# A change to a kernel

A Trainium2 kernel in raw Bass. Each change is traced through the code before it is run; then its result is given, and at the end why.

## The inputs

From the reference program:

~~~python
D_MODEL = 1024
BATCH = 1
SEQ = 512
DEPTH = 2
N_META = 16
HG_HEADS = 8
HG_KDIM = 128
HG_VDIM = 128
HG_WIDTH = HG_HEADS * HG_VDIM
HG_QK_WIDTH = HG_HEADS * HG_KDIM
CHUNK = 16
AT_HEADS = 8
AT_HEAD_DIM = 64
AT_WIDTH = AT_HEADS * 2 * AT_HEAD_DIM
MIX_WIDTH = HG_WIDTH + AT_WIDTH
Q_BLOCK = 128
ROPE_THETA = 10000.0
NORM_EPS = 1e-6
F_FLOOR = 1e-30
IN_COLS = (HG_QK_WIDTH, HG_QK_WIDTH, HG_QK_WIDTH, HG_WIDTH, HG_WIDTH,
           AT_WIDTH, AT_WIDTH, AT_WIDTH, AT_WIDTH)
IN_WIDTH = 9216
kernel_name = "hymba_hgrn2_diffattn_encoder"
_drawn_inputs = setup_inputs
def setup_inputs(seed: int = 0) -> dict:
    key = jax.random.key(seed)
    ks = jax.random.split(key, 10)
    f32 = jnp.float32
    return {
        "x": jax.random.normal(ks[0], (BATCH, SEQ, D_MODEL), f32),
        "meta_tokens": jax.random.normal(ks[1], (N_META, D_MODEL), f32),
        "norm_g": 1.0 + 0.02 * jax.random.normal(ks[2], (DEPTH, D_MODEL), f32),
        "w_in": jax.random.normal(ks[3], (DEPTH, D_MODEL, IN_WIDTH), f32) * D_MODEL ** -0.5,
        "hg_lb_logits": jax.random.normal(ks[4], (DEPTH, 2, HG_QK_WIDTH), f32),
        "hg_norm_g": 1.0 + 0.02 * jax.random.normal(ks[5], (DEPTH, HG_VDIM), f32),
        "diff_lambda": 0.1 * jax.random.normal(ks[6], (DEPTH, 4, AT_HEAD_DIM), f32),
        "diff_subln_g": 1.0 + 0.02 * jax.random.normal(ks[7], (DEPTH, 2 * AT_HEAD_DIM), f32),
        "w_out": jax.random.normal(ks[8], (DEPTH, MIX_WIDTH, D_MODEL), f32) * MIX_WIDTH ** -0.5,
        "final_norm_g": 1.0 + 0.02 * jax.random.normal(ks[9], (D_MODEL,), f32),
    }
def setup_inputs(seed=0):
    import zlib
    import numpy as np
    out = dict(_drawn_inputs(seed))
    spreads = {}
    factors = {'hg_norm_g': 4.737, 'diff_subln_g': 6.23, 'final_norm_g': 2.855}
    for name, (base, spread) in spreads.items():
        noise = np.random.default_rng([zlib.crc32(name.encode()), seed]).standard_normal(out[name].shape)
        drawn = base * np.exp(spread * noise) if base else spread * noise
        out[name] = jnp.asarray(drawn.astype(out[name].dtype))
    for name, factor in factors.items():
        out[name] = (out[name] * factor).astype(out[name].dtype)
    return out
~~~

## The kernel

This version passes the check below. Parts that the changes do not touch are left out, as marked.

~~~python
import math
from contextlib import ExitStack
import concourse.bass as bass
import numpy as np
from concourse import mybir
P = 128
DEPTH = 2
D_MODEL = 1024
N_META = 16
SEQ = 512
T = N_META + SEQ
HALF = T // 2
HG_HEADS = 8
AT_HEADS = 8
AT_HEAD_DIM = 64
HEADS = HG_HEADS + AT_HEADS
# ... lines 17 to 22 left out
N_CHUNKS = SEQ // P
HALF_CHUNK = P // 2
N_RAW = 2
N_CUT = 3
BLOCK = 32
N_BLOCKS = P // BLOCK
LEVELS = 8
META_LEVELS = 5
HG_TILES = ("zf", "zb", "q", "v", "g")
AT_TILES = ("aq", "ak", "av", "ag")
LAST = DEPTH - 1
# ... lines 34 to 36 left out
TOTALS_AT = {}
# ... lines 38 to 55 left out
LAYER_UNITS = len(UNITS)
FIRST_UNIT = {c: next(i for i, u in enumerate(UNITS) if u[1] == c and u[0] != "outA") for c in range(HEADS)}
OUT_A_END = max(i for i, u in enumerate(UNITS) if u[0] == "outA") + 1
OUT_B = UNITS.index(("outB", HEADS, 0, HEADS - 1))
# ... lines 60 to 64 left out
WARM_UP = 18
TURN_KEYS = LEVELS + 1
# ... lines 67 to 74 stand in the diff
HG_FEED = (2, 4, 5, 3, 3, 3, 3, 3, 3, 3, 3, 3, 2)
SHORT_FEED = (2, 4, 5, 3, 3, 3, 3, 3, 3, 2, 3, 3, 2)
# ... lines 77 to 83 left out
def stack_steps(l, c):
    last = 2 * query_chunks(l) - 1
    return (TURN_KEYS, TURN_KEYS + 1) if c < HG_HEADS else (last, last + 1)
def low_steps(l, c):
    last = 2 * query_chunks(l) - 1
    return (TURN_KEYS + 1, TURN_KEYS + 2) if c < HG_HEADS else (last + 1, last + 1)
# ... lines 90 to 102 left out
def own_pieces(c):
    first, end = fed_units(c)
# ... lines 105 to 119 left out
def units_after(c, s):
    earlier, now = pieces_by(c, s - 2), pieces_by(c, s - 1)
    last = {i: at for at, (i, k) in enumerate(fed_pieces(c)) if k == pieces_per_unit(c) - 1}
# ... lines 123 to 135 left out
def gated_by(l, what, c):
    at = l * (3 * HG_HEADS + AT_HEADS)
# ... lines 138 to 152 left out
    for i, at in sorted(LANDED.items()):
        while at in taken:
# ... lines 155 to 169 left out
def units_followed(c, s):
    wide = c == HG_HEADS
# ... lines 172 to 190 left out
def encoder_trunk(nc, x_t, w_units, norm_g, lb_logits, hg_gain, lambdas, at_gain, final_g,
# ... lines 192 to 194 left out
    i32 = mybir.dt.int32
# ... lines 196 to 199 left out
    with ctx:
        def sb(name, shape, dt=f32):
            return ctx.enter_context(nc.sbuf_tensor(name, shape, dt))
        def sem(name):
            return ctx.enter_context(nc.semaphore(name))
# ... lines 205 to 207 left out
        mix_hi = sb("mix_hi", [P, 8, T], f32r)
        mix_lo = sb("mix_lo", [P, 8, T], f32r)
# ... lines 210 to 216 stand in the diff
        g_in = sb("g_in", [P, DEPTH, KT])
        g_final = sb("g_final", [P, KT])
# ... lines 219 to 228 left out
        decay = sb("decay", [P, 4, T])
        ops = sb("ops", [P, 2, 4, T])
        qk_dec = sb("qk_dec", [P, 2, 2, T])
# ... lines 232 to 245 stand in the diff
        v_scratch = nc.dram_tensor("v_scratch", (P, N_BLOCKS, N_CHUNKS * BLOCK), f32, kind="Internal").ap()
        v_meta = sb("v_meta", [P, P])
        cols = sb("cols", [P, 2 * N_CHUNKS, P])
        state_f = sb("state_f", [P, N_CHUNKS, P])
        state_b = sb("state_b", [P, N_CHUNKS, P])
# ... lines 251 to 256 stand in the diff
        o_inv = sb("o_inv", [P, N_CHUNKS + 1])
        rows_base = sb("rows_base", [P, N_CHUNKS])
# ... lines 259 to 269 left out
        pair = ctx.enter_context(nc.psum_tensor("pair", [P, 2, 512], f32))
        far = ctx.enter_context(nc.psum_tensor("far", [P, 2, 512], f32))
        main, meta = far[:, 0, :], far[:, 1, :]
# ... lines 273 to 280 left out
        pads_set = sem("pads_set")
# ... lines 282 to 286 left out
        qk_ready = sem("qk_ready")
# ... lines 288 to 302 stand in the diff
        v_turned = sem("v_turned")
        v_ready = sem("v_ready")
# ... lines 305 to 308 left out
        o_done = sem("o_done")
        sq_ready = sem("sq_ready")
        o_taken = sem("o_taken")
# ... lines 312 to 316 left out
        mixed = sem("mixed")
# ... lines 318 to 370 left out
        both = slice(0, HALF)
# ... lines 372 to 386 left out
        def block_half(x, m, half):
            first = 0 if m < N_META else N_META
            return x[:, :, first:T].rearrange("p a (b h m) -> p a b h m", h=2, m=m)[:, :, :, half, :]
        def block_totals(a, m, half):
            n = (T if m <= N_META else SEQ) // m
            skip = 1 if m == N_META else 0
            src = gate_f[:, a, 0:T] if m == 1 else \
# ... lines 394 to 410 left out
        def turned_out(j, half):
            other = 1 - last_unit % 2
            return ((pair[:, 0, :], pair[:, 1, :]), (main[:, :], proj[other][:, 1, :]),
                    (proj[other][:, 0, :], proj[1 - other][:, 0, :]), (pair[:, 0, :], pair[:, 1, :]))[j][half]
        def token_half(b):
            return slice(b * SEQ // 2, (b + 1) * SEQ // 2)
        def h_half(b):
            return slice(N_META + b * SEQ // 2, N_META + (b + 1) * SEQ // 2)
        def halves_of(c, first, m, cols_at, n):
            at = ops[:, c % 2, first, cols_at:cols_at + n]
            return bass.AP(tensor=at.tensor, offset=at.offset,
                           ap=[[8 * T, P], [2 * m, n // (2 * m)], [T + m, 2], [1, m]])
        def moved_halves(c, first, m):
            at = 0 if m < N_META else N_META
            whole = halves_of(c, first, m, at, T - at)
            part, blocks, half, one = whole.ap
            return bass.AP(tensor=whole.tensor, offset=whole.offset, ap=[part, half, blocks, one])
        def own_dots():
            at = dots[:, 0, :]
            return bass.AP(tensor=at.tensor, offset=at.offset, ap=[at.ap[0], [2, T // 2], [T + 1, 2]])
# ... lines 431 to 438 stand in the diff
            n_pairs = (T if m < N_META else SEQ) // (2 * m)
            across = at.ap[1][0]
            start, stride = (skip + 1, across - 1) if first == KF else (across + skip + 1, -across - 1)
            return bass.AP(tensor=at.tensor, offset=at.offset + start,
                           ap=[at.ap[0], [stride, 2], [2, n_pairs], [0, m]])
# ... lines 444 to 447 left out
        def _(sp):
            def stack_other(a):
                sp.wait_ge(stack_lo, 4 * a + 2)
                for comp, rows in enumerate(comps):
                    sp.dma_start(q_stack[comps[1 - comp], comp, :].bitcast(f32), gate_f[rows, 2, :])\
                        .then_inc(stacked, 16)
                sp.wait_ge(stack_hi, 4 * (a + 1))
                for comp, rows in enumerate(comps):
                    sp.dma_start(k_stack[comps[1 - comp], comp, :].bitcast(f32),
                                 k_stack[rows, comp, :].bitcast(f32)).then_inc(stacked, 16)
            def load(u):
# ... lines 459 to 461 left out
                if u == N_RAW:
                    for dst, src in ((ident[:, :], identity), (lb[:, :, :], lb_logits), (g_hg[:, :], hg_gain),
                                     (g_at[:, :], at_gain), (g_final[:, :], final_g),
                                     (lam_in[:, :, :, :], lambdas)):
                        sp.dma_start(dst, src).then_inc(consts_in, 16)
                if u == N_RAW + 1:
                    sp.dma_start(masks[:, :, :], level_masks).then_inc(masks_in, 16)
# ... lines 469 to 490 left out
            def read_values(n):
                sp.wait_ge(v_written, 16 * N_BLOCKS * (n + 1))
                if n > 0:
                    sp.wait_ge(o_taken, n)
# ... lines 495 to 499 left out
            for l in range(DEPTH):
                u = loads_until(u, l * LAYER_STEPS - 1)
                write_values(l * HEADS)
                for c in range(HEADS):
                    for s in range(steps_of(c)):
                        at = HG_STEPS * c + s
                        if s == 1:
                            read_values(l * HEADS + c)
                        if c + 1 < HEADS and at == VALUES_TAKEN[c + 1] + 1:
                            write_values(l * HEADS + c + 1)
                        u = loads_until(u, l * LAYER_STEPS + at)
# ... lines 511 to 517 left out
        def _(pool):
            pool.memset(ones[:, :], 1.0).then_inc(ones_set, 1)
# ... lines 520 to 522 left out
            pool.memset(v_meta[:, :], 0.0).then_inc(pads_set, 1)
            pool.memset(score_meta[:, :], 0.0).then_inc(pads_set, 1)
# ... lines 525 to 531 stand in the diff
                    pool.wait_ge(o_scaled, n)
                pool.tensor_scalar(o_inv[:, :], o_sums[:, :], P * NORM_EPS, None, ALU.add)\
# ... lines 534 to 537 left out
            def cut_mixed(n):
                pool.wait_ge(mix_hi_ready, n + 1)
                ts = tokens(n // HEADS, "outA")
                pool.tensor_tensor(mix_lo[:, n % 8, ts], mixed_t[:, ts],
                                   mix_hi[:, n % 8, ts].bitcast(f32), ALU.subtract)\
# ... lines 543 to 551 left out
        def _(act):
            own = [0]
            first_squares = [0]
            def step(ins):
                own[0] += 1
                ins.then_inc(act_step, 1)
                return own[0]
# ... lines 559 to 624 left out
            def gate(l, i):
# ... lines 626 to 629 left out
                if what in ("zf", "zb"):
                    d = 0 if what == "zf" else 1
                    row = d * HG_HEADS + c
# ... lines 633 to 638 left out
                    act.activation(a, a, ACT.Identity, scale=one_minus_lb[:, l, row:row + 1],
                                   bias=lb[:, l, row:row + 1]).then_inc(gated, 1)
                    act.activation(ops[:, c % 2, (KF, KB)[d], tokens(l, what)], b, ACT.Copy,
                                   scale=one_minus_lb[:, l, row:row + 1]).then_inc(k_scaled, 1)
# ... lines 643 to 648 left out
            def copy_v(n):
                act.wait_ge(v_turned, n + 1)
                act.activation(v_meta[0:N_META, :], meta[0:N_META, 0:P], ACT.Copy).then_inc(v_ready, 1)
            def scale_output(n):
                act.wait_ge(o_inv_ready, n + 1)
                chunks = query_chunks(n // HEADS)
                for j in range(chunks):
                    rows = P if j < N_CHUNKS else N_META
                    ins = act.activation(o_rows[0:rows, j, :], o_rows[0:rows, j, :], ACT.Copy,
                                         scale=o_inv[0:rows, j:j + 1])
                    if j < chunks - 1:
                        step(ins)
# ... lines 661 to 702 stand in the diff
                    act.activation(cols[:, first:4, :],
                                   pair[:, 0, first * P:].rearrange("p (c n) -> p c n", c=4 - first),
                                   ACT.Copy).then_inc(k_ready, 1)
                if s == TURN_KEYS + 1:
                    act.wait_ge(k_turned, 2 * g + 2)
                    step(act.activation(cols[:, 4:7, :],
                                        pair[:, 1, 0:3 * P].rearrange("p (c n) -> p c n", c=3), ACT.Copy))
                    act.activation(cols[0:N_META, 7, :], meta[0:N_META, 0:P], ACT.Copy)\
                        .then_inc(k_ready, 1)
                if s == HG_STEPS - 1:
                    if n > 0:
                        act.wait_ge(o_turned, turned(n))
                    act.wait_ge(o_done, g + 1)
                    chunks = query_chunks(l)
                    ins = act.activation(o_rows[:, 0:N_CHUNKS, :],
                                         main[:, :].rearrange("p (c n) -> p c n", c=4), ACT.Copy)
# ... lines 719 to 721 left out
                    ins.then_inc(o_taken, 1)
                    act.wait_ge(o_taken, n + 1)
# ... lines 724 to 739 left out
            def attend(l, c, s):
# ... lines 741 to 755 left out
                if comp == 0 and 2 <= i < 2 + chunks:
# ... lines 757 to 763 left out
                    act.activation(o_rows[0:rows, j, :], meta[0:rows, 0:P], ACT.Copy, scale=inv)\
                        .then_inc(pv_read if j < chunks - 1 else o_taken, 1)
                    if j < chunks - 1:
                        act.wait_ge(pv_read, before(a, 4, AT_HEADS) + j + 1)
                    else:
                        act.wait_ge(o_taken, n + 1)
# ... lines 770 to 784 left out
            def round_mixed(l, c):
# ... lines 786 to 788 left out
                act.wait_ge(mixed, n + 1)
                ts = tokens(l, "outA")
                act.activation(mix_hi[:, c % 8, ts], mixed_t[:, ts], ACT.Copy).then_inc(mix_hi_ready, 1)
            act.wait_ge(ones_set, 4)
            act.wait_ge(pads_set, 6)
# ... lines 794 to 804 left out
            for l in range(DEPTH):
# ... lines 806 to 810 left out
                for i, what in enumerate(HG_TILES):
                    raise_next(l * LAYER_UNITS + i)
# ... lines 813 to 820 stand in the diff
                        (hgrn if c < HG_HEADS else attend)(l, c, s)
# ... lines 822 to 864 left out
        def _(dve):
            own = [0]
            def step(ins):
                own[0] += 1
                ins.then_inc(dve_step, 1)
                return own[0]
# ... lines 871 to 915 left out
            def cut_low(u):
                dve.wait_ge(hi_cut, u + 1)
                dve.tensor_tensor(w_lo[:, u % N_CUT, :, :], w_raw[:, u % N_RAW, :, :],
                                  w_hi[:, u % N_CUT, :, :].bitcast(f32), ALU.subtract).then_inc(lo_cut, 1)
# ... lines 920 to 946 left out
            def evacuate(l, i):
# ... lines 948 to 956 left out
                if what in ("zf", "zb", "g"):
                    if 2 * g + (what == "g") > 0:
                        dve.wait_ge(k_scaled, 2 * g + (what == "g"))
                    dst = stage[:, use % 2, 1 if what == "g" else 0, :]
                elif what == "ag":
                    dst = stage[:, use % 2, 1, :]
                elif what == "q":
                    if g > 0:
                        dve.wait_ge(dots_ready, 2 * g)
                        dve.wait_ge(qk_ready, (g - 1) * READY + 2)
                    dst = q_raw
                else:
                    if l * HEADS + c > 0:
                        dve.wait_ge(v_turned, l * HEADS + c)
                    dst = v_t[:, :]
                dve.tensor_tensor(rows_of(l, what, dst), grown(l, what, result(t)), rows_of(l, what, rms_inv),
                                  ALU.mult).then_inc(evacuated[t % 2], 1)
            def block_values(l, c):
                t, n = l * LAYER_UNITS + value_unit(c), l * HEADS + c
                dve.wait_ge(evacuated[t % 2], evac_count(t))
                if n > 0:
                    dve.wait_ge(v_written, 16 * N_BLOCKS * n)
# ... lines 979 to 1006 left out
            def follow(l, i):
# ... lines 1008 to 1018 left out
                if what == "outC":
                    for tile in range(EARLY_TILES):
                        first = l * LAYER_UNITS + unit_of(tile)
                        dve.wait_ge(evacuated[first % 2], evac_count(first))
# ... lines 1023 to 1066 left out
            def stack_low(a, i):
                for comp, rows in enumerate(comps):
                    dve.wait_ge(stack_hi, 4 * a + 2 * i + comp + 1)
                    low = gate_f[rows, 2, :] if i == 0 else k_low[rows, comp, :]
# ... lines 1071 to 1103 stand in the diff
                n_pairs = (T - first) // (2 * m)
                out_at = TOTALS_AT[2 * m]
                if lv > 1:
                    after(made["totals"])
                made["totals"] = step(dve.tensor_tensor(
                    totals[:, :, out_at:out_at + n_pairs],
                    block_totals(slice(0, 2), m, 0), block_totals(slice(0, 2), m, 1), ALU.mult))
            def start_operands(l, c):
# ... lines 1112 to 1118 stand in the diff
                t = l * LAYER_UNITS + FIRST_UNIT[c] + 2
                dve.wait_ge(evacuated[t % 2], evac_count(t))
# ... lines 1121 to 1124 left out
                dve.tensor_tensor(own_dots(), k_sum.rearrange("p (b h) -> p b h", h=2),
                                  q_raw.rearrange("p (b h) -> p b h", h=2), ALU.mult).then_inc(dots_ready, 1)
            def face_keys(g, c):
                dve.wait_ge(qk_ready, g * READY + 2)
                part, blocks, half, _ = halves_of(c, KF, 1, 0, T).ap
                keys, queries = halves_of(c, KF, 1, 0, T), halves_of(c, QB, 1, 0, T)
                keys = bass.AP(tensor=keys.tensor, offset=keys.offset, ap=[part, blocks, half])
# ... lines 1132 to 1141 stand in the diff
                    dve.wait_ge(k_copied, g * COPIES + lv - 1)
                    dve.wait_ge(k_widened, g * TURNS + lv - 1)
                    after(made["totals"])
                else:
                    dve.wait_ge(dots_ready, 2 * (g + 1))
                keys = moved_halves(c, KF, m)
                dve.tensor_tensor(keys, keys, facing_totals(m, KF), ALU.mult).then_inc(k_widened, 1)
            def widen_queries(g, c, lv):
# ... lines 1150 to 1153 left out
                queries = moved_halves(c, QB, m)
                dve.tensor_tensor(queries, queries, facing_totals(m, QB), ALU.mult).then_inc(qk_ready, 1)
            def chain_back(l, g):
                dve.wait_ge(kv_done, 2 * g + 1)
                if g > 0:
                    dve.wait_ge(o_done, g)
                w = step(dve.tensor_copy(state_b[:, 3, :], pair[:, 0, 3 * P:4 * P]))
                at = TOTALS_AT[P]
# ... lines 1162 to 1166 left out
            def chain_forward(g):
                dve.wait_ge(kv_done, 2 * g + 2)
                w = step(dve.tensor_copy(state_f[:, 0, :], pair[:, 1, 0:P]))
                at = TOTALS_AT[P]
# ... lines 1171 to 1189 left out
            def gate_main(l, c):
# ... lines 1191 to 1200 left out
                else:
                    ins.then_inc(mixed, 1)
            def gate_meta(l, c):
# ... lines 1204 to 1207 left out
                dve.scalar_tensor_tensor(mixed_t[:, 0:N_META], meta[:, 0:N_META], gain,
                                         gates[:, c % 2, 0:N_META], ALU.mult, ALU.mult).then_inc(mixed, 1)
            def hgrn(l, c, s):
# ... lines 1211 to 1216 left out
                elif s == 1:
# ... lines 1218 to 1220 left out
                elif s <= LEVELS:
                    lv = s - 1
# ... lines 1223 to 1239 stand in the diff
                    chain_back(l, g)
                elif s == TURN_KEYS + 2:
# ... lines 1242 to 1244 left out
            def row_max(a, i, comp):
                rows = P if i < 4 else N_META
                dve.wait_ge(s_done, 2 * before(a, 5, AT_HEADS) + 2 * i + comp + 1)
                dve.tensor_reduce(neg_max[0:rows, i % 2, comp:comp + 1], pair[0:rows, :, both],
# ... lines 1249 to 1360 left out
        def _(pe):
# ... lines 1362 to 1390 left out
            def last_piece(l, tile):
# ... lines 1392 to 1399 left out
                for w, x, p in ((wh, mix_hi, 0), (wh, mix_lo, 1), (wl, mix_hi, 2)):
                    for n, cols_n in enumerate((slice(N_META, T),) if l == LAST else halves):
                        out = last_out(l, tile)[:, n, 0:SEQ if l == LAST else HALF]
# ... lines 1403 to 1408 left out
            def sum_squares(n):
                pe.wait_ge(h_sq_added, (n + 1) * (KT - 2))
                for b, keys in enumerate(halves):
                    pe.matmul(far[:, b, both], ones[:, :], sq[:, keys], start=True, stop=False)
                pe.wait_ge(h_sq, (n + 1) * KT)
                for b, keys in enumerate(halves):
                    ins = pe.matmul(far[:, b, both], ones[:, :], decay[:, (KT - 1) % 4, keys],
                                    start=False, stop=True)
                ins.then_inc(h_sq_summed, 1)
            def warm_up():
# ... lines 1419 to 1425 stand in the diff
                    pe.wait_ge(lo_cut, t + 1)
# ... lines 1427 to 1433 left out
            def sum_squared():
                pe.wait_ge(h_sq_added, (DEPTH + 1) * (KT - 2))
                for j in range(N_CHUNKS):
                    ins = pe.matmul(main[:, j:j + 1], sq[:, chunk(j)], ones[:, 0:1], start=True, stop=True)
# ... lines 1438 to 1446 left out
            def turn_rows(j, halves_now=(0, 1)):
                for half in halves_now:
# ... lines 1449 to 1452 left out
                    if j == 1 and half == 0:
                        pe.wait_ge(base_ready, 1)
                    if j == 2 and half == 0:
                        pe.wait_ge(evacuated[(last_unit - 1) % 2], evac_count(last_unit - 1))
                    if j == 3:
                        pe.wait_ge(out_by_dve if half else out_by_act, 1)
                    for tile in range(4 * half, 4 * half + 4):
                        at = (tile - 4 * half) * P
                        ins = pe.transpose(turned_out(j, half)[:, at:at + P],
                                           gained_out(tile)[:, j * P:(j + 1) * P], ident[:, :])
                    ins.then_inc(out_turned, 1)
            def turn_v(l, c):
                if l == 0 and c == 0:
                    pe.wait_ge(consts_in, 16 * 6)
                t = l * LAYER_UNITS + FIRST_UNIT[c] + (3 if c < HG_HEADS else 2)
                pe.wait_ge(evacuated[t % 2], evac_count(t))
# ... lines 1469 to 1510 stand in the diff
                    ins = pe.transpose(main[:, j * P:(j + 1) * P], o_rows[:, j, :], ident[:, :])
                ins.then_inc(o_turned, 1)
            def turn_meta(n):
                if n // HEADS == LAST:
                    return
                pe.transpose(meta[:, 0:P], o_rows[:, N_CHUNKS, :], ident[:, :])\
                    .then_inc(o_turned, 1)
            def hgrn(l, c, s):
                n, g = l * HEADS + c, l * HG_HEADS + c
                if 3 <= s <= LEVELS:
                    if s == 3:
                        if n > 0:
# ... lines 1523 to 1539 stand in the diff
                    ins.then_inc(k_turned, 1)
                    pe.wait_ge(v_ready, n + 1)
# ... lines 1542 to 1548 stand in the diff
                        .then_inc(k_turned, 1)
                    pe.wait_ge(k_ready, 2 * g + 1)
                    pe.wait_ge(v_landed, 16 * (n + 1))
                    for j in range(first_back(l), N_CHUNKS):
                        ins = pe.matmul(pair[:, 0, j * P:(j + 1) * P], cols[:, j, :], v_main(j),
                                        start=True, stop=True)
                    ins.then_inc(kv_done, 1)
                elif s == TURN_KEYS + 2:
                    pe.wait_ge(k_ready, 2 * g + 2)
                    pe.matmul(pair[:, 1, 0:P], cols[:, 7, :], v_meta[:, :], start=True, stop=True)
                    for j in range(N_CHUNKS - 1):
                        ins = pe.matmul(pair[:, 1, (j + 1) * P:(j + 2) * P], cols[:, 4 + j, :],
# ... lines 1561 to 1564 left out
                elif s == HG_STEPS - 1:
                    pe.wait_ge(states_ready, g + 1)
                    if c > 0:
                        pe.wait_ge(mixed, n)
# ... lines 1569 to 1582 left out
                    ins.then_inc(o_done, 1)
            def attend(l, c, s):
# ... lines 1585 to 1605 left out
                if s == 2:
                    pe.wait_ge(v_ready, n + 1)
# ... lines 1608 to 1619 left out
                if comp == 1 and 1 <= i < 1 + chunks:
                    j = i - 1
                    rows = P if j < 4 else N_META
                    if j == 0:
                        pe.wait_ge(mixed, n)
# ... lines 1625 to 1632 left out
            for l in range(DEPTH):
# ... lines 1634 to 1646 left out
                pe.wait_ge(o_taken, (l + 1) * HEADS)
# ... lines 1648 to 1675 left out
def packed_weights(w_in, w_out):
# ... lines 1677 to 1679 left out
    for l in range(DEPTH):
        for i, (what, c, j, _) in enumerate(UNITS):
            if what == "outC":
                tile = w_out[l][-P:].reshape(P, KT, P).transpose(1, 0, 2).reshape(D_MODEL, P)
            elif what in ("outA", "outB"):
                rows = slice(0, D_MODEL) if what == "outA" else slice(D_MODEL, 2 * D_MODEL)
                tile = w_out[l][rows, j * P:(j + 1) * P]
            else:
                at = group[what] * D_MODEL + (c % HG_HEADS) * P
                tile = w_in[l][:, at:at + P]
# ... lines 1690 to 1693 left out
def constants():
    s, t = np.meshgrid(np.arange(P), np.arange(P), indexing="ij")
# ... lines 1696 to 1701 stand in the diff
    rope = np.empty((P, 2, T), np.float32)
    row = np.arange(P)
    pair = (row % AT_HEAD_DIM) // 2
    rope[:, 0] = np.cos(ang)[pair]
    rope[:, 1] = np.sin(ang)[pair] * np.where(row % 2 == 0, -1.0, 1.0)[:, None]
    return masks, np.eye(P, dtype=np.float32), rope
def kernel(x, meta_tokens, norm_g, w_in, hg_lb_logits, hg_norm_g, diff_lambda, diff_subln_g,
# ... lines 1709 to 1711 left out
    x, meta_tokens, norm_g, w_in, w_out = (np.asarray(a) for a in (x, meta_tokens, norm_g, w_in, w_out))
    hg_lb_logits, hg_norm_g, diff_lambda, diff_subln_g, final_norm_g = (
        np.asarray(a) for a in (hg_lb_logits, hg_norm_g, diff_lambda, diff_subln_g, final_norm_g))
    tokens = np.concatenate([meta_tokens, x[0]], axis=0)
    masks, identity, rope = constants()
# ... lines 1717 to 1738 left out
~~~

## The check

Each version is built for the chip and then run in the instruction-level simulator with its race detector on. The run must end, and the outputs must be finite and agree with the reference within bounds. A version can fail by a data race, a semaphore race, a deadlock, NaN or inf, wrong values, a read of memory that it has not written, or a refusal by the build. The simulator fills memory that was never written with NaN and refuses most reads of bytes that still belong to an earlier tile. The race detector takes semaphore waits and drains, with what follows from them, as order. Queue order serves between TensorE's matmuls and transposes, except in the row-tile case below; on another engine it does not order a compute instruction's write after an earlier compute instruction's read, whatever the distance. It also counts as data races, when nothing orders them, two engines on one PSUM bank and 32-partition quadrant, reads included; two matmuls from different row tiles of one tiling mode into one bank and quadrant; and two Pool instructions in which different Q7 cores both read or both write the same 16 partitions, the cores being counted from each operand's start partition. A wait on an engine's compute instruction covers its earlier compute instructions. Most reads of SBUF or PSUM bytes last written under another tensor's name are refused, padding included.

## Change 1, to the kernel above

~~~diff
--- before.py
+++ after.py
@@ -67,8 +67,11 @@
 HG_STEPS = LEVELS + 5
 KF, KB, QB, QF = range(4)
 TURNS = LEVELS - 1
-PRODUCTS = LEVELS - 2
-NEAR_STEP = 5
+PAIRS = (LEVELS - 2) // 2
+PAIR_STEPS = (4, 6, 8)
+FIRST_READ = 5
+BLENDS = 6
+META_AT = P
 COPIES = LEVELS - 2
 READY = LEVELS + 1
 AT_STEPS = 2 * 6 + 1
@@ -210,7 +213,7 @@
         w_raw = sb("w_raw", [P, N_RAW, KT, P])
         w_hi = sb("w_hi", [P, N_CUT, KT, P], f32r)
         w_lo = sb("w_lo", [P, N_CUT, KT, P], f32r)
-        masks = sb("masks", [P, LEVELS - 1, P], i32)
+        masks = sb("masks", [P, LEVELS - 1, HALF_CHUNK], i32)
         ident = sb("ident", [P, P])
         ones = sb("ones", [P, P])
         cos_sin = sb("cos_sin", [P, 2, T])
@@ -232,14 +235,14 @@
         dots = decay[:, 0:2, :]
         q_raw = qk_dec[:, 1, 0, :]
         k_sum = qk_dec[:, 1, 1, :]
-        k_level = qk_dec[:, 0, :, :]
-        parity = sb("parity", [P, 2, P], f32r)
+        parity = sb("parity", [P, 2, BLOCK])
         q_level = sb("q_level", [P, 2, T])
         q_stack = sb("q_stack", [P, 2, T], f32r)
         k_stack = sb("k_stack", [P, 2, T], f32r)
         k_low = sb("k_low", [P, 2, T], f32r)
         gates = sb("gates", [P, 2, T])
-        dots_hi, dots_lo = q_stack, k_stack
+        k_levels = (qk_dec[:, 0, 0, :], qk_dec[:, 0, 1, :], decay[:, 2, :])
+        q_levels = (q_level[:, 0, :], q_level[:, 1, :], decay[:, 3, :])
         v_t = sb("v_t", [P, T])
         v_blocks = sb("v_blocks", [P, N_CHUNKS * P])
         v_rows = sb("v_rows", [P, N_BLOCKS, N_CHUNKS, BLOCK])
@@ -251,6 +254,7 @@
         lam_in = state_f[:, :, :].rearrange("p a (b d) -> p a b d", b=2)
         lam_prod = state_b[:, 0:DEPTH, :].rearrange("p a (b d) -> p (a b) d", b=2)
         score = sb("score", [P, N_CHUNKS, P])
+        blend = sb("blend", [P, N_CHUNKS, HALF_CHUNK])
         score_meta = sb("score_meta", [P, P])
         o_rows = sb("o_rows", [P, N_CHUNKS + 1, P])
         o_sums = sb("o_sums", [P, N_CHUNKS + 1])
@@ -288,15 +292,12 @@
         k_widened = sem("k_widened")
         parity_set = sem("parity_set")
         dots_ready = sem("dots_ready")
-        dots_raised = sem("dots_raised")
-        dots_cut = sem("dots_cut")
-        near_done = sem("near_done")
-        near_read = sem("near_read")
         k_copied = sem("k_copied")
         q_copied = sem("q_copied")
-        level_done = sem("level_done")
-        level_read = sem("level_read")
-        meta_read = sem("meta_read")
+        levels_done = sem("levels_done")
+        blended = sem("blended")
+        score_filled = sem("score_filled")
+        far_halves = sem("far_halves")
         v_blocked = sem("v_blocked")
         v_written = sem("v_written")
         v_landed = sem("v_landed")
@@ -431,8 +432,25 @@
         def next_dots():
             at = dots[:, 0, :]
             return bass.AP(tensor=at.tensor, offset=at.offset + 1, ap=[at.ap[0], [2, T // 2], [T - 1, 2]])
-        def products_done(g, lv):
-            return g * PRODUCTS + lv - 1
+        def pair_of(lv):
+            return (lv - 2) // 2
+        def level_keys(lv):
+            return k_levels[lv % len(k_levels)]
+        def level_queries(lv):
+            return q_levels[lv % len(q_levels)]
+        def level_result(lv):
+            bank = main if pair_of(lv) == 0 else pair[:, pair_of(lv) - 1, :]
+            at = lv % 2 * 2 * P
+            return bank[:, at:at + 2 * P].rearrange("p (c n) -> p c n", c=N_CHUNKS)
+        def near_result():
+            return meta[:, 2 * P:4 * P].rearrange("p (c n) -> p c n", c=N_CHUNKS)
+        def meta_result(lv):
+            at = META_AT + lv * N_META
+            return meta[0:BLOCK, at:at + N_META]
+        def block_mask(lv):
+            return masks[:, lv - 1, :].unsqueeze(1).to_broadcast([P, N_CHUNKS, HALF_CHUNK])
+        def token_blocks(x, b):
+            return x[:, N_META:T].rearrange("p (c b r) -> p c b r", c=N_CHUNKS, r=BLOCK)[:, :, b, :]
         def facing_totals(m, first):
             at = gate_f[:, :, 0:T] if m == 1 else totals[:, :, TOTALS_AT[m]:TOTALS]
             skip = 1 if m == N_META else 0
@@ -525,7 +543,7 @@
             pool.memset(cols[:, 7, :], 0.0).then_inc(pads_set, 1)
             pool.memset(o_rows[:, N_CHUNKS, :], 0.0).then_inc(pads_set, 1)
             pool.memset(k_low[:, :, :].bitcast(f32), 0.0).then_inc(pads_set, 1)
-            pool.memset(parity[:, :, :].bitcast(f32), 0.0).then_inc(pads_set, 1)
+            pool.memset(parity[:, :, :], 0.0).then_inc(pads_set, 1)
             def invert_rms(n):
                 pool.wait_ge(sq_ready, n + 1)
                 if n > 0:
@@ -661,42 +679,46 @@
                     else:
                         ins.then_inc(o_scaled, 1)
             def copy_first_level(g):
-                act.wait_ge(level_done, products_done(g, 2))
+                act.wait_ge(levels_done, g * PAIRS + 1)
+                if g > 0:
+                    act.wait_ge(score_filled, g)
+                act.activation(blend[:, :, :], level_result(2), ACT.Copy).then_inc(blended, 1)
+            def copy_far_halves(g):
+                act.wait_ge(levels_done, (g + 1) * PAIRS)
                 if g > 0:
                     act.wait_ge(o_done, g)
-                act.activation(score[:, :, :], pair[:, 0, :].rearrange("p (c n) -> p c n", c=N_CHUNKS),
-                               ACT.Copy).then_inc(level_read, 1)
-            def raise_dots(g):
-                act.wait_ge(dots_ready, 2 * (g + 1))
-                act.activation(dots_hi[:, :, :], dots, ACT.Copy).then_inc(dots_raised, 1)
+                for half in range(2):
+                    rows = slice(half * HALF_CHUNK, (half + 1) * HALF_CHUNK)
+                    facing = slice((1 - half) * HALF_CHUNK, (2 - half) * HALF_CHUNK)
+                    act.activation(score[rows, :, facing], level_result(LEVELS - 1)[rows, :, :], ACT.Copy)\
+                        .then_inc(far_halves, 1)
             def copy_keys(g, c, lv):
                 act.wait_ge(k_widened, g * TURNS + lv - 1)
-                if lv > 3:
-                    act.wait_ge(level_done, products_done(g, lv - 2))
+                if lv - len(k_levels) >= 2:
+                    act.wait_ge(levels_done, g * PAIRS + pair_of(lv - len(k_levels)) + 1)
                 m = 2 ** (lv - 1)
                 first = 0 if m < N_META else N_META
-                dst = k_level[:, lv % 2, first:T].rearrange("p (b h m) -> p b h m", h=2, m=m)
+                dst = level_keys(lv)[:, first:T].rearrange("p (b h m) -> p b h m", h=2, m=m)
                 act.activation(dst, halves_of(c, KF, m, first, T - first), ACT.Copy).then_inc(k_copied, 1)
             def copy_queries(g, c, lv):
                 act.wait_ge(qk_ready, g * READY + lv + 1)
-                if lv > 3:
-                    act.wait_ge(level_done, products_done(g, lv - 2))
+                if lv - len(k_levels) >= 2:
+                    act.wait_ge(levels_done, g * PAIRS + pair_of(lv - len(k_levels)) + 1)
                 m = 2 ** (lv - 1)
                 first = 0 if m < N_META else N_META
-                dst = q_level[:, lv % 2, first:T].rearrange("p (b h m) -> p b h m", h=2, m=m)
+                dst = level_queries(lv)[:, first:T].rearrange("p (b h m) -> p b h m", h=2, m=m)
                 act.activation(dst, halves_of(c, QB, m, first, T - first), ACT.Copy).then_inc(q_copied, 1)
             def hgrn(l, c, s):
                 n, g = l * HEADS + c, l * HG_HEADS + c
+                if s == FIRST_READ:
+                    copy_first_level(g)
                 if 2 <= s <= TURNS:
                     copy_keys(g, c, s)
                     copy_queries(g, c, s)
-                if s == 2:
-                    raise_dots(g)
-                if s == 3:
-                    copy_first_level(g)
                 if s == 2 and c > 0:
                     scale_output(n - 1)
                 if s == TURN_KEYS:
+                    copy_far_halves(g)
                     copy_v(n)
                     act.wait_ge(k_turned, 2 * g + 1)
                     first = first_back(l)
@@ -813,8 +835,8 @@
                     if what in ("zf", "zb", "g"):
                         gate(l, i)
                 if l == 0:
-                    step(act.activation(parity[:, 0, :].rearrange("p (n h) -> p n h", h=2)[:, :, 0], ones[:, 0:P // 2], ACT.Copy))
-                    act.activation(parity[:, 1, :].rearrange("p (n h) -> p n h", h=2)[:, :, 1], ones[:, 0:P // 2], ACT.Copy)\
+                    step(act.activation(parity[:, 0, :].rearrange("p (n h) -> p n h", h=2)[:, :, 0], ones[:, 0:BLOCK // 2], ACT.Copy))
+                    act.activation(parity[:, 1, :].rearrange("p (n h) -> p n h", h=2)[:, :, 1], ones[:, 0:BLOCK // 2], ACT.Copy)\
                         .then_inc(parity_set, 1)
                 for c in range(HEADS):
                     for s in range(steps_of(c)):
@@ -1071,33 +1093,30 @@
                     dve.tensor_tensor(low, gate_f[rows, i, :],
                                       (q_stack, k_stack)[i][rows, comp, :].bitcast(f32),
                                       ALU.subtract).then_inc(stack_lo, 1)
-            def copy_level(g, lv):
-                dve.wait_ge(level_done, products_done(g, lv))
-                src = pair[:, lv % 2, :].rearrange("p (c n) -> p c n", c=N_CHUNKS)
-                dve.wait_ge(level_read, products_done(g, lv - 1))
-                if lv == NEAR_STEP:
-                    dve.wait_ge(near_read, g + 1)
+            def blend_level(g, lv):
+                dve.wait_ge(levels_done, g * PAIRS + pair_of(lv) + 1)
                 if g == 0:
                     dve.wait_ge(masks_in, 16)
-                mask = masks[:, lv - 1, :].unsqueeze(1).to_broadcast([P, N_CHUNKS, P])
-                dve.copy_predicated(score[:, :, :], mask, src).then_inc(level_read, 1)
-            def copy_near(g):
-                dve.wait_ge(near_done, g + 1)
-                dve.wait_ge(level_read, products_done(g, NEAR_STEP - 1))
-                mask = masks[:, 0, :].unsqueeze(1).to_broadcast([P, N_CHUNKS, P])
-                dve.copy_predicated(score[:, :, :], mask, main[:, :].rearrange("p (c n) -> p c n", c=N_CHUNKS))\
-                    .then_inc(near_read, 1)
+                dve.wait_ge(blended, g * BLENDS + (1 if lv == 3 else lv - 1))
+                dve.copy_predicated(blend[:, :, :], block_mask(lv), level_result(lv)).then_inc(blended, 1)
+            def blend_near(g):
+                dve.wait_ge(blended, g * BLENDS + 2)
+                dve.copy_predicated(blend[:, :, :], block_mask(1), near_result()).then_inc(blended, 1)
+            def fill_score(g):
+                dve.wait_ge(blended, (g + 1) * BLENDS)
+                if g > 0:
+                    dve.wait_ge(o_done, g)
+                for half in range(2):
+                    rows = slice(half * HALF_CHUNK, (half + 1) * HALF_CHUNK)
+                    ins = dve.tensor_copy(score[rows, :, rows], blend[rows, :, :])
+                ins.then_inc(score_filled, 1)
             def copy_meta_levels(g):
-                dve.wait_ge(level_done, products_done(g, META_LEVELS - 1))
-                w = step(dve.tensor_copy(score_meta[0:N_META, 0:N_META], meta[0:N_META, N_META:2 * N_META]))
+                dve.wait_ge(levels_done, g * PAIRS + pair_of(META_LEVELS - 1) + 1)
+                w = step(dve.tensor_copy(score_meta[0:N_META, 0:N_META], meta_result(1)[0:N_META, :]))
                 for lv in range(2, META_LEVELS):
                     after(w)
-                    ins = dve.copy_predicated(score_meta[0:N_META, 0:N_META], masks[0:N_META, lv - 1, 0:N_META],
-                                              meta[0:N_META, lv * N_META:(lv + 1) * N_META])
-                    if lv < META_LEVELS - 1:
-                        w = step(ins)
-                    else:
-                        ins.then_inc(meta_read, 1)
+                    w = step(dve.copy_predicated(score_meta[0:N_META, 0:N_META], masks[0:N_META, lv - 1, 0:N_META],
+                                                 meta_result(lv)[0:N_META, :]))
             def total_pairs(lv):
                 m = 2 ** (lv - 1)
                 first = 0 if m < N_META else N_META
@@ -1112,7 +1131,7 @@
                 g = l * HG_HEADS + c
                 dve.wait_ge(k_scaled, 2 * (g + 1))
                 if g > 0:
-                    dve.wait_ge(dots_raised, g)
+                    dve.wait_ge(levels_done, g * PAIRS)
                 dve.tensor_tensor(k_sum, ops[:, c % 2, KF, :], ops[:, c % 2, KB, :], ALU.add)\
                     .then_inc(qk_ready, 1)
                 dve.wait_ge(qk_ready, g * READY + 1)
@@ -1132,10 +1151,6 @@
                 queries = bass.AP(tensor=queries.tensor, offset=queries.offset + half[0],
                                   ap=[part, blocks, [-half[0], 2]])
                 dve.tensor_tensor(next_dots(), keys, queries, ALU.mult).then_inc(dots_ready, 1)
-            def cut_dots(g):
-                dve.wait_ge(dots_raised, g + 1)
-                dve.tensor_tensor(dots_lo[:, :, :], dots, dots_hi[:, :, :].bitcast(f32), ALU.subtract)\
-                    .then_inc(dots_cut, 1)
             def widen_keys(g, c, lv):
                 m = 2 ** (lv - 1)
                 if lv > 1:
@@ -1223,17 +1238,19 @@
                     widen_queries(g, c, lv)
                     if lv < TURNS:
                         widen_keys(g, c, lv + 1)
-                    if lv > 2:
-                        copy_level(g, lv)
                     if lv < TURNS:
                         total_pairs(lv + 1)
-                    if lv == 2:
-                        cut_dots(g)
-                    if s == NEAR_STEP:
-                        copy_near(g)
-                    if lv == META_LEVELS - 1 and l < LAST:
-                        copy_meta_levels(g)
+                    if s == PAIR_STEPS[0] + 1:
+                        blend_level(g, 3)
+                        blend_near(g)
+                    elif s == PAIR_STEPS[1] + 1:
+                        blend_level(g, 4)
+                        blend_level(g, 5)
+                        if l < LAST:
+                            copy_meta_levels(g)
                 elif s == TURN_KEYS:
+                    blend_level(g, 6)
+                    fill_score(g)
                     if c > 0:
                         gate_main(l, c - 1)
                 elif s == TURN_KEYS + 1:
@@ -1419,7 +1436,8 @@
                 pe.wait_ge(ones_set, 1)
                 for i in range(WARM_UP):
                     at = i % N_CHUNKS * P
-                    pe.matmul(pair[:, i // N_CHUNKS % 2, at:at + P], ones[:, :], ones[:, :], start=True, stop=True)
+                    bank = (main, meta, pair[:, 0, :], pair[:, 1, :])[i // N_CHUNKS % 4]
+                    pe.matmul(bank[:, at:at + P], ones[:, :], ones[:, :], start=True, stop=True)
             def half_piece(b, k):
                 t = last_unit
                 if b == k == 0:
@@ -1469,42 +1487,42 @@
                 if l * HEADS + c > 0:
                     pe.wait_ge(o_taken, l * HEADS + c)
                 pe.transpose(meta[0:N_META, 0:P], v_t[:, 0:N_META], ident[:, :]).then_inc(v_turned, 1)
-            def near_level(l, g, n):
+            def near_level(l, g):
                 if g == 0:
                     pe.wait_ge(parity_set, 1)
-                if n > 0:
-                    pe.wait_ge(o_taken, n)
-                if n > 0 and n % HEADS == 0:
-                    pe.wait_ge(mixed, n)
-                pe.wait_ge(dots_cut, g + 1)
-                for part, x in enumerate((dots_hi, dots_lo)):
+                pe.wait_ge(dots_ready, 2 * (g + 1))
+                if l < LAST:
                     for row in range(2):
-                        first, last = part + row == 0, part + row == 2
-                        if l < LAST:
-                            pe.matmul(meta[0:N_META, N_META:2 * N_META], parity[:, row, 0:N_META],
-                                      x[:, row, 0:N_META], start=first, stop=last)
-                        ins = pe.matmul(main[:, :], parity[:, row, :], x[:, row, N_META:T],
-                                        start=first, stop=last)
-                ins.then_inc(near_done, 1)
-            def level(l, g, c, lv):
-                if lv >= 4:
-                    pe.wait_ge(level_read, products_done(g, lv - 2))
+                        pe.matmul(meta_result(1), parity[:, row, :], dots[:, row, 0:N_META],
+                                  start=(row == 0), stop=(row == 1))
+                for row in range(2):
+                    for b in range(N_BLOCKS):
+                        at = b % 2 * BLOCK
+                        pe.matmul(near_result()[b * BLOCK:(b + 1) * BLOCK, :, at:at + BLOCK], parity[:, row, :],
+                                  token_blocks(dots[:, row, :], b), start=(row == 0), stop=(row == 1))
+            def level(l, g, lv):
                 pe.wait_ge(k_copied, g * COPIES + lv - 1)
                 pe.wait_ge(q_copied, g * COPIES + lv - 1)
+                keys, queries = level_keys(lv), level_queries(lv)
                 if lv < META_LEVELS and l < LAST:
-                    pe.matmul(meta[0:HALF_CHUNK, lv * N_META:(lv + 1) * N_META], k_level[:, lv % 2, 0:HALF_CHUNK],
-                              q_level[:, lv % 2, 0:N_META], start=True, stop=True)
+                    pe.matmul(meta_result(lv), keys[:, 0:BLOCK], queries[:, 0:N_META], start=True, stop=True)
                 for j in range(N_CHUNKS):
-                    for half in range(2):
-                        facing = 1 - half if lv == LEVELS - 1 else half
-                        rows = slice(half * HALF_CHUNK, (half + 1) * HALF_CHUNK)
-                        at = j * P + facing * HALF_CHUNK
-                        keys = N_META + j * P + half * HALF_CHUNK
-                        ins = pe.matmul(pair[rows, lv % 2, at:at + HALF_CHUNK],
-                                        k_level[:, lv % 2, keys:keys + HALF_CHUNK],
-                                        q_level[:, lv % 2, N_META + at:N_META + at + HALF_CHUNK],
+                    for b in range(N_BLOCKS):
+                        at = N_META + j * P + b * BLOCK
+                        if lv == LEVELS - 1:
+                            facing, wide, to = N_META + j * P + (1 - b // 2) * HALF_CHUNK, HALF_CHUNK, 0
+                        else:
+                            other = b ^ 1 if lv == LEVELS - 2 else b
+                            facing, wide, to = N_META + j * P + other * BLOCK, BLOCK, other % 2 * BLOCK
+                        ins = pe.matmul(level_result(lv)[b * BLOCK:(b + 1) * BLOCK, j, to:to + wide],
+                                        keys[:, at:at + BLOCK], queries[:, facing:facing + wide],
                                         start=True, stop=True)
-                ins.then_inc(level_done, 1)
+                return ins
+            def level_pair(l, g, lv):
+                if lv == 2:
+                    near_level(l, g)
+                level(l, g, lv)
+                level(l, g, lv + 1).then_inc(levels_done, 1)
             def turn_main(n):
                 pe.wait_ge(o_scaled, n + 1)
                 for j in range(N_CHUNKS):
@@ -1523,17 +1541,15 @@
                             pe.wait_ge(o_taken, n)
                         if c > 0:
                             pe.wait_ge(states_ready, g)
-                    if s == NEAR_STEP:
-                        near_level(l, g, n)
-                    level(l, g, c, s - 1)
+                        if n > 0 and c == 0:
+                            pe.wait_ge(mixed, n)
+                    if s in PAIR_STEPS:
+                        level_pair(l, g, 2 + 2 * PAIR_STEPS.index(s))
                     if s == LEVELS:
-                        if l < LAST:
-                            pe.wait_ge(meta_read, g + 1)
-                        pe.wait_ge(near_read, g + 1)
                         turn_v(l, c)
                 elif s == TURN_KEYS:
                     pe.wait_ge(k_widened, (g + 1) * TURNS)
-                    pe.wait_ge(level_read, products_done(g, LEVELS - 2))
+                    pe.wait_ge(blended, g * BLENDS + 5)
                     for j in range(first_back(l), N_CHUNKS):
                         ins = pe.transpose(pair[:, 0, j * P:(j + 1) * P], ops[:, c % 2, KB, chunk(j)],
                                            ident[:, :])
@@ -1542,7 +1558,8 @@
                     if c > 0:
                         turn_main(n - 1)
                 elif s == TURN_KEYS + 1:
-                    pe.wait_ge(level_read, products_done(g, LEVELS - 1))
+                    pe.wait_ge(blended, (g + 1) * BLENDS)
+                    pe.wait_ge(far_halves, 2 * (g + 1))
                     for j in range(N_CHUNKS - 1):
                         pe.transpose(pair[:, 1, j * P:(j + 1) * P], ops[:, c % 2, KF, chunk(j)], ident[:, :])
                     pe.transpose(meta[0:N_META, 0:P], ops[:, c % 2, KF, 0:N_META], ident[:, :])\
@@ -1696,6 +1713,7 @@
     level = np.zeros((P, P), np.int64)
     for lv in range(1, LEVELS):
         level[(s ^ t) >= 2 ** (lv - 1)] = lv
+    level = np.concatenate([level[i:i + HALF_CHUNK, i:i + HALF_CHUNK] for i in range(0, P, HALF_CHUNK)])
     masks = np.stack([(level <= lv if lv == 1 else level == lv) for lv in range(1, LEVELS)], axis=1).astype(np.int32)
     inv = np.float32(ROPE_THETA) ** (-np.arange(0, AT_HEAD_DIM, 2, dtype=np.float32) / np.float32(AT_HEAD_DIM))
     ang = np.arange(T, dtype=np.float32)[None, :] * inv.astype(np.float32)[:, None]
~~~

### Trace

1. Hunks in order.
 - Constants: PRODUCTS and NEAR_STEP go; PAIRS = 3, PAIR_STEPS = (4, 6, 8), FIRST_READ = 5, BLENDS = 6 and META_AT = 128 arrive.
 - `masks` shrinks to [P, 7, 64].
 - `parity` becomes fp32 [P, 2, 32]; `k_levels` and `q_levels` rotate over three buffers, with `decay[:, 2, :]` and `decay[:, 3, :]` as the new ones.
 - New `blend` [P, 4, 64] in SBUF.
 - Semaphores: `levels_done`, `blended`, `score_filled` and `far_halves` replace the level, near, meta and dots-raise/cut ones.
 - Helpers: `level_result` places levels 2,3 in `main`, 4,5 in `pair[:, 0]`, 6,7 in `pair[:, 1]`; near goes to `meta[:, 256:512]`, meta levels from column 128.
 - Pool: the parity memset loses its bitcast.
 - ACT: `copy_first_level` fills `blend`; new `copy_far_halves`; `raise_dots` goes.
 - ACT: the parity fill is narrower.
 - DVE: `blend_level`, `blend_near`, `fill_score`, `copy_meta_levels`, `start_operands`; `cut_dots` goes; the step schedule changes.
 - PE: warm-up covers four banks; near and level matmuls use 32-column tiles; waits change at steps 3 to 10.
 - Host: level masks fold to 64 columns.

2. Masks and geometry. `level[i:i + HALF_CHUNK, i:i + HALF_CHUNK]` for i = 0, 64 concatenates to [128, 64], then stacks to [128, 7, 64], which matches `masks`. For lv 2 to 5, block b writes rows 32b..32b+31 at `to = b % 2 * 32`. For lv 6, `other = b ^ 1` fills the opposite 32 columns. Level 6 is exactly 32 <= s^t < 64, so its mask replaces every off-diagonal block. Level 7 is 64 wide and goes to the facing half of `score`. Shapes and values close.

3. Does `copy_first_level` read unwritten PSUM? It copies [P, 4, 64] while lv 2 wrote only diagonal 32-blocks. Warm-up has i = 0..17: i = 0..3 main, 4..7 meta, 8..11 pair 0, 12..15 pair 1, 16..17 main. Each bank gets all 512 columns, under the tensor names `far` and `pair`. The stale values are finite, and level 6 overwrites them. `bank = (main, meta, pair[:, 0, :], pair[:, 1, :])[i // N_CHUNKS % 4]` closes it.

4. Near accumulation. Row 0 issues b = 0..3 with start, then row 1 without. Each b writes its own quadrant, and the Trainium skill's PSUM page gives a zero region of one bank per written quadrant. No start comes between row 0 and row 1 in a quadrant. `meta_result(1)` finishes both rows earlier, and later meta levels start after near is complete. Stationary and moving operands are both fp32 and K is 128, so no row tile arises. This closes.

5. Count of `blended` at g = 0: ACT copy 1, level 3 waits 1 and gives 2, near waits 2 and gives 3, level 4 waits 3 and gives 4, level 5 gives 5, level 6 waits 5 and gives 6. At g = 1 the ACT copy waits `score_filled` 1, which follows `blended` 6. The chain is ordered. `levels_done` rises three times per head from PE alone.

6. Buffer rotation: lv 5 reuses lv 2's buffer and waits `g * PAIRS + pair_of(2) + 1`; lv 6 waits on pair 0 and lv 7 on pair 1. PE step 6 can finish pair 1 after ACT step 5, so no cycle forms: ACT step 7 needs PE step 6, and PE step 8 needs ACT step 7. Other uses of `decay[:, 2:4]` lie in omitted lines and are not judged.

7. Does the meta bank stay ordered at `turn_v`? The waits on `meta_read` and `near_read` at PE step 8 are gone. PE level 7 waits `q_copied` for lv 7; ACT's `copy_queries` for lv 7 waits `qk_ready` at g*9 + 8. `face_keys` waits g*9 + 2 before the widenings, so counts +3 to +9 belong to `widen_queries` 1 to 7, and +8 is `widen_queries(6)`, at DVE step 7. That covers `blend_near` at DVE step 5. `copy_meta_levels` comes later in step 7, after `widen_queries(6)`, so this chain does not cover it. `turn_v` then writes `meta[0:N_META, 0:P]` in the same bank and quadrant 0. Its printed waits, on `consts_in`, `evacuated` and `o_taken`, concern earlier work. Feed waits in omitted lines, such as those on `lo_cut`, might cover it, so this is a probable race and not a settled one.

8. Who reads bank `pair[:, 1, :]` after the last pair? PE step 8 writes level 6 at columns 0..255 and level 7 at columns 256..511, since `bank = main if pair_of(lv) == 0 else pair[:, pair_of(lv) - 1, :]` gives pair 1 for both. At step TURN_KEYS = 9, ACT runs `copy_far_halves`, which reads `level_result(LEVELS - 1)[rows, :, :]` for rows 0..63 and 64..127. At the same step DVE runs `blend_level(g, 6)`, which reads `level_result(6)` on all 128 partitions. Columns differ; bank and quadrants are the same.

9. Are those two reads ordered? At g = 0, ACT waits `levels_done` 3 and nothing more before its copies; for g > 0 it adds `o_done` g, which is a PE increment of the previous head. DVE waits `levels_done` 3, `masks_in` and `blended` 5. `blended` 5 comes from DVE's own level 5. ACT's only increment to `blended` is the copy at step 5, before the far copies. `far_halves` is waited for only by PE at step 10: `pe.wait_ge(far_halves, 2 * (g + 1))`. `blended` 6 is waited for by PE and by `fill_score`, never by ACT before the far copies. After the shared wait, no edge runs from ACT's copies to DVE's level-6 read, nor back. The Trainium skill's PSUM page says a ScalarE read with a VectorE read in one bank and quadrant collides even at disjoint columns.

10. Could an omitted ACT or DVE line separate them? ACT's entry to step 9 would have to wait, directly or through other engines, on `blend_level(g, 6)` or an instruction DVE issues after it, or DVE's entry on ACT's far copy or a later ACT instruction. `copy_far_halves` is first among ACT's step-9 work and `blend_level` first in DVE's branch, both printed in full; their increments after these reads come too late for the other's entry. At g = 0 nothing printed supplies either edge.

11. Remaining places. The two `score` writers touch disjoint columns in each partition half, so they do not overlap. PE step 9 overwrites pair 0 after `blended` g*6 + 5, which covers levels 4 and 5. PE step 10 overwrites pair 1 after both readers. `score_meta` reaches PE through `blended` 6, later on DVE.

12. Weighing: no shape, count or value fault appears. The pair-1 bank is read by ACT and DVE with no order in the first head, and the detector needs no overlap in time to see it. The meta-bank gap of step 7 is a second, less certain fault of the same kind, possibly met a little earlier. The forecast is a PSUM bank conflict reported as a data race.

Verdict before the run: it fails with a data race (chance of passing: 5 in 100).

### Result

The version failed with a data race.

~~~text
PsumBankConflict: PSUM bank conflict (core 0): DVE READ(far) and the earlier PE WRITE(far) both use PSUM bank 7, partitions 0-31, and nothing orders them: the earlier instruction is PE instruction #427 and engine DVE is only synchronized with PE instructions through #390.
Prior Instruction I-8993 :  PE Matmult wait:S[q_copied]>=3 out=[dt.float32@far_set+704:[[1024, 32], [1, 16]]] in=[dt.float32@q_level_set+528:[[1056, 128], [1, 16]], dt.float32@qk_dec_set+528:[[2112, 128], [1, 32]]] start_tensor_calc=True stop_tensor_calc=True tile_size=(128, 32) tile_position=(0, 0) 
Current Instruction I-4269 : DVE CopyPredicated wait:S[blended]>=2 out=[dt.float32@blend_set:[[256, 128], [1, 256]]] in=[dt.int32@masks_set:[[448, 128], [0, 4], [1, 64]], dt.float32@far_set+768:[[1024, 128], [1, 256]]]  update:S[blended]++1
~~~

## Trying a fix

PE wrote `far` at 704: bank `meta`, column 192, so `meta_result(4)` (128 + 4 * 16), quadrant 0. DVE reads `far` at 768, `near_result()`, with `blended` >= 2: `blend_near`. The change put near scores and meta levels in one bank. PE writes level 4 in step 6, waiting only for level 4's copies, while `blend_near` runs in DVE step 5. The trace missed this pair. PE has to wait for `blended` g * BLENDS + 3 before level 4; this covers every near read. The same slip stands at trace steps 7 and 9: `turn_v` against `copy_meta_levels`, and `blend_level(g, 6)` against `copy_far_halves`. Moving the meta copies ahead of level 4's blend lets a `blended` + 5 wait cover them; a `far_halves` wait orders the other pair.

~~~diff
--- before.py
+++ after.py
@@ -1245,9 +1245,10 @@
                         blend_near(g)
                     elif s == PAIR_STEPS[1] + 1:
+                        if l < LAST:
+                            copy_meta_levels(g)
                         blend_level(g, 4)
                         blend_level(g, 5)
-                        if l < LAST:
-                            copy_meta_levels(g)
                 elif s == TURN_KEYS:
+                    dve.wait_ge(far_halves, 2 * (g + 1))
                     blend_level(g, 6)
                     fill_score(g)
@@ -1522,4 +1523,6 @@
                 if lv == 2:
                     near_level(l, g)
+                elif lv == 4:
+                    pe.wait_ge(blended, g * BLENDS + 3)
                 level(l, g, lv)
                 level(l, g, lv + 1).then_inc(levels_done, 1)
@@ -1547,4 +1550,5 @@
                         level_pair(l, g, 2 + 2 * PAIR_STEPS.index(s))
                     if s == LEVELS:
+                        pe.wait_ge(blended, g * BLENDS + 5)
                         turn_v(l, c)
                 elif s == TURN_KEYS:
~~~

PE steps 6 and 8 now wait for DVE steps 5 and 7, and DVE step 9 waits for the first work of ACT step 9, as earlier steps already wait through `k_copied`. No printed edge closes a cycle. All four `blended` waits keep counts that only later, ordered increments exceed. The remaining risks are feed work in left-out lines forming a cycle, and left-out users of `decay[:, 2:4]` or the banks. A pass is the more likely outcome. Chance of passing: 76 in 100.

The patched version passed the check.

The run confirms that the patched version passes, though it was not run on a chip. The patch cures the named race. The waits added for `turn_v` and `copy_far_halves` answer orders missing from the printed lines, but no run tested either alone. Given up is overlap: level 4 waits even when `l == LAST` writes no meta level. The four `blended` waits of the try are those of PE: two stood before, and the patch adds two, beside one wait on `far_halves` in DVE.

## Why change 1 failed

The deciding rule is the message's: a TensorE write and a VectorE read in one bank and quadrant must be ordered, even at disjoint columns; by the Trainium skill's PSUM page the two collide when they come at once. In the earlier kernel the near scores of the main tokens lay in `main`, so their read could not meet the write of a meta level in the meta bank. A chip would raise an error, and the read could return wrong data, whenever the two overlap in time.

The trace in hindsight. The outcome was reached by a wrong cause: step 12 rested on ACT and DVE reading `pair[:, 1, :]`, whereas the message names a PE write and a DVE read in `meta`. Step 1 has a slip that changes nothing: the first meta level, `meta_result(1)`, starts at column 128 + 16 = 144, not at 128. Step 6 places the other uses of `decay[:, 2:4]` in omitted lines, but the printed `sum_squares` reads `decay[:, (KT - 1) % 4, keys]`, which is plane 3 with `KT` = 8; neither run reported a fault there. Step 4 closed near on PE order alone and never asked who reads it while later meta levels write. Step 7 tested that bank only against `turn_v` and left a doubt to omitted feed lines.

The failing run settles neither of the two faults named, which come later in the head. The patched version orders both pairs, so its pass does not show whether either would have been reported alone.

To carry over. When a change moves a result into a PSUM bank that another result already uses, list every access that TensorE, ScalarE and VectorE make to that bank and quadrant, reads included and at any column. For each pair on two different engines, find what orders one after the other, directly or through other waits.
